# A change to a kernel

A Trainium2 kernel in raw Bass. Each change is traced through the code before it is run; then its result is given, and at the end why.

## The inputs

From the reference program:

~~~python
D_MODEL = 1024
BATCH = 1
SEQ = 512
DEPTH = 1
DEC_BATCH = 1
DEC_SEQ = 32
PAST_LEN = 256
CHUNK = 64
Q_BLOCK = 128
HEAD_DIM = 64
N_HEADS_A = 8
N_HEADS_B = 8
WIDTH_A = N_HEADS_A * HEAD_DIM
WIDTH_B = N_HEADS_B * HEAD_DIM
IDX_HEADS = 8
IDX_DIM = 64
TOPK_MAX = 256
ROPE_THETA = 500000.0
EPS = 1e-6
NEG_INF = -1e30
D_IN = 4 * WIDTH_A + IDX_HEADS * IDX_DIM + IDX_DIM + IDX_HEADS + 4 * WIDTH_B + 2 * D_MODEL
kernel_name = "dsa_stickbreaking_gated_hybrid_step"
_drawn_inputs = setup_inputs
def setup_inputs(seed: int = 0) -> dict:
    key = jax.random.key(seed)
    ks = jax.random.split(key, 16)
    nrm = lambda k, shape, scale: jax.random.normal(k, shape, jnp.float32) * scale
    return {
        "x_prompt": nrm(ks[0], (BATCH, SEQ, D_MODEL), 1.0),
        "x_sample": nrm(ks[1], (DEC_BATCH, DEC_SEQ, D_MODEL), 1.0),
        "cache_a_k": nrm(ks[2], (DEPTH, DEC_BATCH, PAST_LEN, N_HEADS_A, HEAD_DIM), 1.0),
        "cache_a_v": nrm(ks[3], (DEPTH, DEC_BATCH, PAST_LEN, N_HEADS_A, HEAD_DIM), 1.0),
        "cache_idx_k": nrm(ks[4], (DEPTH, DEC_BATCH, PAST_LEN, IDX_DIM), 1.0),
        "cache_b_k": nrm(ks[5], (DEPTH, DEC_BATCH, PAST_LEN, N_HEADS_B, HEAD_DIM), 1.0),
        "cache_b_v": nrm(ks[6], (DEPTH, DEC_BATCH, PAST_LEN, N_HEADS_B, HEAD_DIM), 1.0),
        "norm_g": 1.0 + nrm(ks[7], (DEPTH, D_MODEL), 0.02),
        "w_in": nrm(ks[8], (DEPTH, D_MODEL, D_IN), D_MODEL ** -0.5),
        "q_norm_g": 1.0 + nrm(ks[9], (DEPTH, HEAD_DIM), 0.02),
        "k_norm_g": 1.0 + nrm(ks[10], (DEPTH, HEAD_DIM), 0.02),
        "idx_k_norm_g": 1.0 + nrm(ks[11], (DEPTH, IDX_DIM), 0.02),
        "w_a_out": nrm(ks[12], (DEPTH, WIDTH_A, D_MODEL), WIDTH_A ** -0.5),
        "w_b_out": nrm(ks[13], (DEPTH, WIDTH_B, D_MODEL), WIDTH_B ** -0.5),
        "w_o": nrm(ks[14], (DEPTH, D_MODEL, D_MODEL), D_MODEL ** -0.5),
    }
def setup_inputs(seed=0):
    import zlib
    import numpy as np
    out = dict(_drawn_inputs(seed))
    spreads = {}
    factors = {'cache_b_k': 3.033, 'norm_g': 2.844, 'q_norm_g': 8.0, 'idx_k_norm_g': 2.759}
    for name, (base, spread) in spreads.items():
        noise = np.random.default_rng([zlib.crc32(name.encode()), seed]).standard_normal(out[name].shape)
        drawn = base * np.exp(spread * noise) if base else spread * noise
        out[name] = __import__('jax').numpy.asarray(drawn.astype(out[name].dtype))
    for name, factor in factors.items():
        out[name] = (out[name] * factor).astype(out[name].dtype)
    return out
~~~

## The kernel

This version passes the check below. Parts that the changes do not touch are left out, as marked.

~~~python
from contextlib import ExitStack
import numpy as np
import concourse.bass as bass
from concourse import mybir
F32 = mybir.dt.float32
F32R = mybir.dt.float32r
BF16 = mybir.dt.bfloat16
ALU = mybir.AluOpType
ACT = mybir.ActivationFunctionType
AX = mybir.AxisListType
P = 128
D = 1024
KC = D // P
SEQ, DEC, PAST = 512, 32, 256
NT = SEQ + DEC
HALF_NT = NT // 2
H, HD = 8, 64
PAIRS = H // 2
# ... lines 19 to 25 left out
EPS = 1e-6
# ... lines 27 to 38 left out
GB = GA + D
# ... lines 40 to 44 left out
PACK = 1280
KIND = {"vb": "tm", "ka": "tm", "qa": "tm", "va": "tm", "kb": "fm", "qb": "fm", "ub": "fm", "ua": "fm"}
COL = {"vb": VB, "kb": KB, "qb": QB, "ka": KA, "qa": QA, "va": VA, "ua": UA, "ub": UB}
UNITS = [(n, KIND[n[:2]]) for n in ("vb0", "vb1", "ka0", "ka1", "kb0", "kb1", "qb0", "qb1", "ub0", "qa0", "qa1", "ub1",
# ... lines 49 to 54 left out
for _d in range(D // P):
    UNITS += [(f"mix{_d}", "mix")]
    if _d + 3 < D // P:
        UNITS += [(f"gate{_d + 3}", "gate")]
UNITS += [(f"out{_o}", "out") for _o in range(D // UC)]
# ... lines 60 to 142 left out
def build(nc, x_kw_qi, cache_a_k, cache_a_v, cache_idx_k, cache_b_k, cache_b_v, q_norm_g, k_norm_g,
# ... lines 144 to 146 left out
    with ExitStack() as ctx:
# ... lines 148 to 150 left out
        def sb(name, cols, dt=F32):
            at = place[0]
            place[0] += (4 * cols + 31) // 32 * 32
            return sb_at(name, cols, dt, at)
        def sem(name):
            return ctx.enter_context(nc.semaphore(name))
        def by(c, ap):
            return ap.rearrange("p (c n) -> p c n", c=c)
        xhi = by(KC, sb("xhi", KC * NT, F32R)[:, :])
        xlo = by(KC, sb("xlo", KC * NT, F32R)[:, :])
        raw = by(2, sb("raw", 2 * KC * UC)[:, :])
        whi = by(2, sb("whi", 2 * KC * UC, F32R)[:, :])
        wlo = by(2, sb("wlo", 2 * KC * UC, F32R)[:, :])
        at_v = place[0]
        vals = by(7, sb("vals", 7 * W)[:, :])
        at_q = place[0]
        q_flat = sb("q_flat", H * NT)[:, :]
        qP = by(PAIRS, q_flat[:, 0:PAIRS * NT])
        suA = by(PAIRS, q_flat[:, PAIRS * NT:H * NT])
        at_k = place[0]
        kT = by(PAIRS, sb("kT", PAIRS * KEYS)[:, :])
        at_tm = place[0]
        tm = by(5, sb("tm", 5 * D)[:, :])
        at_wk = place[0]
        wk_flat = sb("wk", 5 * PACK)[:, :]
        wk = by(5, wk_flat)
        at_o = place[0]
        oT_flat = sb("oT", 2 * PAIRS * NT)[:, :]
        oT = by(2 * PAIRS, oT_flat)
        bias = sb("bias", PACK)[:, :]
        bias_s = sb("bias_s", SKEYS)[:, :]
        bias_r = sb("bias_r", SKEYS)[:, :]
        low_part = bias_r[:, 0:UC]
        square = sb("square", W)[:, :]
        rot = by(2, sb("rot", 2 * 2 * 9 * ROT)[:, :])
        ident = sb("ident", P)[:, :]
        silu_tmp = sb("silu_tmp", HALF_NT)[:, :]
        ident_b = sb("ident_b", P // 2)[:, :].bitcast(BF16)
        later = sb("later", P // 2)[:, :].bitcast(BF16)
        later_s = sb("later_s", DEC // 2)[:, :].bitcast(BF16)
# ... lines 191 to 200 stand in the diff
        nrs = by(5, sb("nrs", 5 * H)[:, :])
        wis = by(5, sb("wis", 5 * H)[:, :])
        wis_s = sb("wis_s", 8)[:, :]
        top = by(4, sb("top", 4 * 8)[:, :])
        mx = sb("mx", 8)[:, :]
        nmx = sb("nmx", 8)[:, :]
        esum = sb("esum", 8)[:, :]
        rsum = sb("rsum", 8)[:, :]
        assert place[0] <= nc.sbuf_usable_end, (place[0], nc.sbuf_usable_end)
        stages = [by(4, sb_at(f"stage{k}", 4 * CHUNK_COLS, F32, at)[:, :]) for k, at in enumerate((at_tm, at_wk))]
        fhi = by(KC, sb_at("fhi", KC * FIRST, F32R, at_v)[:, :])
        flo = by(KC, sb_at("flo", KC * FIRST, F32R, at_v + 4 * KC * FIRST)[:, :])
        assert at_v + 8 * KC * FIRST <= at_tm and 16 * CHUNK_COLS <= 16 * PACK
        x_square = by(4, oT_flat[:, 0:4 * NT])
# ... lines 215 to 221 stand in the diff
        iqS = by(H, iq_flat[:, H * SEQ:H * NT])
        iqS4 = by(2, iq_flat[:, H * SEQ:H * NT])
        ikT = by(2, sb_at("ikT", 2 * KEYS, F32R, at_k)[:, :])
        relus = by(4, wk_flat[:, 0:4 * SEQ])
        sig = wk_flat[:, 0:2048].rearrange("p (d r n) -> p d r n", d=2, r=2)
        rest = wk_flat[:, 2048:4096].rearrange("p (d r n) -> p d r n", d=2, r=2)
        aT = wk_flat[:, 4096:6144].rearrange("p (d r n) -> p d r n", d=2, r=2)
        suB = oT[:, 0:PAIRS, :]
        prob = wk_flat[:, 0:2048].rearrange("p (d r n) -> p d r n", d=2, r=2)
        probT = wk_flat[:, 2048:4096].rearrange("p (d r n) -> p d r n", d=2, r=2)
        gring = [by(2, wk_flat[:, c:c + 2 * NT]) for c in (4096, 4096 + 2 * NT, 0)]
        summed = by(2, wk_flat[:, 2 * NT:4 * NT])
        ohi = by(2 * PAIRS, sb_at("ohi", 2 * PAIRS * NT, F32R, at_tm)[:, :])
        olo = by(2 * PAIRS, sb_at("olo", 2 * PAIRS * NT, F32R, at_o)[:, :])
        mhi = by(KC, sb_at("mhi", KC * NT, F32R, at_v)[:, :])
        mlo = by(KC, sb_at("mlo", KC * NT, F32R, at_q + 4 * PAIRS * NT)[:, :])
        res = by(KC, sb_at("res", KC * NT, F32, at_tm)[:, :])
        assert at_v + 4 * KC * NT <= at_q + 4 * PAIRS * NT and at_q + 4 * PAIRS * NT + 4 * KC * NT <= at_tm
        PS = ctx.enter_context(nc.psum_tensor("PS", [P, 8 * 512], F32))
        ps = by(8, PS[:, :])
        flat = PS[:, :]
        x_in = [sem(f"x_in{c}") for c in range(KC)]
        f_in, x0_in, x_hi0 = sem("f_in"), sem("x0_in"), sem("x_hi0")
        raw_ready = [sem("raw_ready0"), sem("raw_ready1")]
        const_in, cache_i_in, cache_bk_in, cache_bv_in, cache_ak_in, cache_av_in, res_in = (
            sem(n) for n in ("const_in", "cache_i_in", "cache_bk_in", "cache_bv_in", "cache_ak_in", "cache_av_in",
# ... lines 248 to 259 stand in the diff
        item_done, item_hi, item_lo, item_out = (sem(n) for n in ("item_done", "item_hi", "item_lo", "item_out"))
        dot_done, relu_done, acc_done = (sem(n) for n in ("dot_done", "relu_done", "acc_done"))
        topk_step, bias_done, bias_rep = (sem(n) for n in ("topk_step", "bias_done", "bias_rep"))
        k_rows, q_rows = sem("k_rows"), sem("q_rows")
        squared, summed_up, rooted, neg_done = (sem(n) for n in ("squared", "summed_up", "rooted", "neg_done"))
        z_done, sig_done, scan_done, a_done, at_done, at_out, pv_done, pv_out = (
            sem(n) for n in ("z_done", "sig_done", "scan_done", "a_done", "at_done", "at_out", "pv_done", "pv_out"))
        lg_done, mx_done, e_done, p_done, pt_done, pt_out, av_done, av_out = (
            sem(n) for n in ("lg_done", "mx_done", "e_done", "p_done", "pt_done", "pt_out", "av_done", "av_out"))
        u_sig, o_hi, o_lo, q_turned = (sem(n) for n in ("u_sig", "o_hi", "o_lo", "q_turned"))
        gates_done, gates_sig, mix_done, mix_used, mixed, m_hi, m_lo = (
            sem(n) for n in ("gates_done", "gates_sig", "mix_done", "mix_used", "mixed", "m_hi", "m_lo"))
        y_done, y_out = sem("y_done"), sem("y_out")
        st_ki, st_kb, st_vb, st_ka, st_va, st_y = (sem(n) for n in ("st_ki", "st_kb", "st_vb", "st_ka", "st_va", "st_y"))
        act_chain, dve_chain, pool_chain = sem("act_chain"), sem("dve_chain"), sem("pool_chain")
        def wview(buf, uu):
            return by(2 * EC if UNITS[uu][1] == "mix" else KC, buf[:, uu % 2, 0:unit_cols(uu)])
        def rows_p(ap):
            ap = ap.rearrange("a b s h d -> (a b s) (h d)") if len(ap.shape) == 5 else ap.rearrange("a b s d -> (a b s) d")
            return ap.rearrange("(t p) n -> p t n", p=P)
        def rows_s(ap):
            return ap.rearrange("a b s h d -> (a b s) (h d)") if len(ap.shape) == 5 else ap.rearrange("a b s d -> (a b s) d")
        def halved(h):
            return slice(HALF_NT * h, HALF_NT * (h + 1))
        def stage(c):
            return stages[c // 4][:, c % 4, :]
        def x_of(c):
            return stage(c)[:, 1:FIRST_AT]
        def gain_of(c):
            return stage(c)[:, 0:1]
# ... lines 290 to 299 left out
        def _(sp):
# ... lines 301 to 312 left out
            load_unit("vb0")
# ... lines 314 to 361 left out
            for name, _ in UNITS[U["gate2"]:]:
                load_unit(name)
                if name == "out1":
                    sp.wait_ge(mix_done, D // P)
# ... lines 366 to 375 left out
        def _(pe):
# ... lines 377 to 379 left out
            for _ in range(12):
                pe.transpose(ps[:, 5, 0:P], ident, ident)
# ... lines 382 to 385 left out
                elif k == 1:
                    pe.wait_ge(x_lo, 1)
                else:
                    pe.wait_ge(f_lo, 1)
                for h in range(2):
                    if k == 0 and h == 1:
                        pe.wait_ge(x_hi, 1)
                    pe.matmul(ps[0:KW, 6 + h, 0:HALF_NT], fpart[b][:, 0, 0:KW], xpart[a][:, 0, halved(h)],
                              start=(k == 0), stop=False)
                    for t in (2 * h, 2 * h + 1):
                        t0, n = TILES[t]
                        pe.matmul(ps[:, t, :], xpart[a][:, 0, t0:t0 + n], fpart[b][:, 0, KW:FIRST],
                                  start=(k == 0), stop=False)
            pe.wait_ge(x_st, 1)
            for b in range(2):
                mm = pe.matmul(ps[0:2 * DEC, 4, :], xst[:, 0, :], fpart[b][:, 0, KW:FIRST], start=(b == 0), stop=False)
            mm.then_inc(chunk_done, 1)
            for c in range(1, KC):
                pe.wait_ge(x_lo, c + 1)
                pe.wait_ge(f_lo, c + 1)
                for h in range(2):
                    for k, (a, b) in enumerate(PASSES):
                        mm = pe.matmul(ps[0:KW, 6 + h, 0:HALF_NT], fpart[b][:, c, 0:KW], xpart[a][:, c, halved(h)],
# ... lines 409 to 437 stand in the diff
                                   start=False, stop=(c == KC - 1 and b == 1))
                mm.then_inc(chunk_done if c < KC - 1 else qi_done, 1)
            def group(g):
                uu, part = GROUPS[g]
                if g == FIRST_GROUP[uu]:
                    pe.wait_ge(w_lo, uu + 1)
                if g == PRE_B[2]:
                    pe.wait_ge(relu_done, len(DOTS))
                if bank_before(g) is not None:
                    group_out_wait(pe, bank_before(g))
                bank = ps[:, BANK[g], :]
                if UNITS[uu][1] == "tm" and part == 4:
                    if uu == 0:
                        pe.wait_ge(x_st, KC + 1)
                    for c in range(KC):
                        for b in range(2):
                            mm = pe.matmul(bank[0:2 * DEC, 0:UC], xst[:, c, :], wview(wpart[b], uu)[:, c, :],
                                           start=(c + b == 0), stop=(c + b == KC))
                    mm.then_inc(group_done, 1)
                    return
                k = 0
                for c in range(KC):
                    if g == 0:
                        pe.wait_ge(xn_lo, c + 1)
                    for a, b in PASSES:
                        w = wview(wpart[b], uu)[:, c, :]
                        if UNITS[uu][1] == "tm":
                            t0, n = TILES[part]
                            out, lhsT, rhs = bank[0:n, 0:UC], xpart[a][:, c, t0:t0 + n], w
                        else:
                            f, h = part
                            out, lhsT, rhs = bank[:, 0:HALF_NT], w[:, P * f:P * f + P], xpart[a][:, c, halved(h)]
                        mm = pe.matmul(out, lhsT, rhs, start=(k == 0), stop=(k == 23))
                        k += 1
                mm.then_inc(group_done, 1)
            def unit(name):
                for g in groups_of(name):
                    group(g)
            pe.wait_ge(kw_raw_out, 2)
            pe.wait_ge(rb_out, 2)
            for t, (t0, n) in enumerate(TILES):
                last = pe.transpose(ps[0:n, 5, KW * t:KW * t + KW], kw_raw[:, t0:t0 + n], ident[0:KW, 0:KW])
            last.then_inc(kw_tr, 1)
            for g in groups_of("vb0"):
                group(g)
            def item(n):
                kind, p = ITEMS[n]
                if n - 6 >= I_ITEMS.stop:
                    pe.wait_ge(item_out, n - 6 - I_ITEMS.stop + 1)
                bank = ps[:, ITEM_BANK[n], :]
                src = {"ik": 5 * P, "ak": W + P * p, "iq": P * p, "aq": P * p}
                if kind in src:
                    for t in range(4):
                        last = pe.transpose(bank[:, P * t:P * t + P], tm[:, t, src[kind]:src[kind] + P], ident)
                else:
                    cols = {"is": [P * q for q in range(PAIRS)] + [5 * P], "ks": [W + P * q for q in range(PAIRS)],
                            "qs": [P * q for q in range(PAIRS)]}[kind]
                    for k, c in enumerate(cols):
                        last = pe.transpose(bank[:, DEC * k:DEC * k + DEC], tm[0:DEC, 4, c:c + P], ident[0:DEC, 0:DEC])
                last.then_inc(item_done, 1)
            pe.wait_ge(i_rows, 1)
            pe.wait_ge(qi_out, 5)
            for n in I_ITEMS:
                item(n)
            for g in groups_of("vb1")[:4]:
                group(g)
# ... lines 504 to 551 left out
            def turn(t, src, ready, out_ready, done):
# ... lines 553 to 556 left out
                for r in range(2):
                    pr = src[:, t % 2, r, :]
                    if t < len(STEPS):
                        for i in blocks:
                            for j in range(i + 1):
                                o, c = turned_at(blocks, i, j), BLOCK_COL[i] + P * j
                                last = pe.transpose(ps[:, 4 + r, o:o + P], pr[:, c:c + P], ident)
                    else:
                        for b in range(3):
                            kn = P if b < 2 else DEC
                            last = pe.transpose(ps[0:kn, 4 + r, P * b:P * b + P], pr[:, P * b:P * b + kn], ident)
# ... lines 568 to 650 left out
            def gate(d, f, halves=(0, 1)):
# ... lines 652 to 656 left out
                for h in halves:
# ... lines 658 to 663 left out
                if halves[-1] == 1:
# ... lines 665 to 688 left out
            def mix(d):
# ... lines 690 to 695 left out
                elif MIX_BANK[d] == 0:
                    pe.wait_ge(gates_sig, gates_sigmoid(D // P - 1, 1))
# ... lines 698 to 709 left out
            for d in range(D // P):
                mix(d)
                if d + EARLY_GATES + 1 < D // P:
# ... lines 713 to 722 left out
            pe.wait_ge(mix_used, D // P - 1)
            pe.wait_ge(m_lo, D // P - 1)
# ... lines 725 to 727 left out
            pe.wait_ge(m_lo, D // P)
            for g in range(3):
                out_group(g, [KC - 1]).then_inc(y_done, 1)
            pe.wait_ge(mix_used, D // P)
# ... lines 732 to 738 left out
        def _(act):
            chain = [0]
            def link(ins):
                chain[0] += 1
                ins.then_inc(act_chain, 1)
                act.wait_ge(act_chain, chain[0])
            def w_high(name):
# ... lines 746 to 756 left out
                    else:
                        act.wait_ge(y_done, 4 * (int(d) + 1))
                n = unit_cols(uu)
                act.activation(whi[:, uu % 2, 0:n], raw[:, uu % 2, 0:n], ACT.Copy).then_inc(w_hi, 1)
            act.dma_start(first_of(0), x_kw_qi[0][:, FIRST_AT:CHUNK_COLS]).then_inc(f_in, 16)
            act.wait_ge(const_ready, 2)
            act.activation(mx[:, 0:2], unity, ACT.Square)
            for c in range(KC):
                if c == 0:
                    act.wait_ge(x0_in, 16)
                    act.activation(xhi[:, 0, halved(0)], x_of(0)[:, halved(0)], ACT.Copy, scale=gain_of(0)).then_inc(x_hi0, 1)
                act.wait_ge(x_in[c], 16)
                if c >= SUM_FIRST:
                    act.wait_ge(x_added, c - 3)
                    act.activation(x_square[:, c % 4, :], x_of(c), ACT.Square).then_inc(x_sq, 1)
                if c == 0:
                    act.activation(xhi[:, 0, halved(1)], x_of(0)[:, halved(1)], ACT.Copy, scale=gain_of(0)).then_inc(x_hi, 1)
                else:
                    act.activation(xhi[:, c, :], x_of(c), ACT.Copy, scale=gain_of(c)).then_inc(x_hi, 1)
                if c >= 1:
                    act.activation(fhi[:, c, :], first_of(c), ACT.Copy).then_inc(f_hi, 1)
                if c < SUM_FIRST:
                    if c >= 4:
                        act.wait_ge(x_added, c - 3)
# ... lines 781 to 794 stand in the diff
                    act.wait_ge(chunk_done, c + 1)
                else:
# ... lines 797 to 802 stand in the diff
                act.activation(kw_raw[:, halved(h)], ps[0:KW, 6 + h, 0:HALF_NT], ACT.Copy).then_inc(kw_raw_out, 1)
            normed_high(KC - 1)
            act.wait_ge(x_rs, 1)
            act.wait_ge(kw_tr, 1)
            act.wait_ge(xn_lo, 4)
            for t, (t0, n) in enumerate(TILES):
                last = act.activation(tm[0:n, t, W:W + KW], ps[0:n, 5, KW * t:KW * t + KW], ACT.Copy, scale=xrs[0:n, t:t + 1])
            last.then_inc(kw_out, 1)
            for t, (t0, n) in enumerate(TILES):
                act.wait_ge(qi_done, t + 1)
                if t == 4:
                    act.activation(qi_low, ps[DEC:2 * DEC, 4, :], ACT.Copy, scale=xrs[DEC:2 * DEC, 4:5])
                act.activation(tm[0:n, t, 0:W], ps[0:n, t, :], ACT.Copy, scale=xrs[0:n, t:t + 1]).then_inc(qi_out, 1)
            def evacuate(g):
                uu, part = GROUPS[g]
                name = UNITS[uu][0]
                act.wait_ge(group_done, g + 1)
                bank = ps[:, BANK[g], :]
                if UNITS[uu][1] == "fm":
                    f, h = part
                    dst = (kT if name[0] == "k" else qP)[:, 2 * int(name[2]) + f, halved(h)]
                    act.activation(dst, bank[:, 0:HALF_NT], ACT.Copy,
                                   scale=1.0 if name[0] == "k" else HD ** -0.5).then_inc(group_act, 1)
                    return
# ... lines 827 to 837 left out
                ins = act.activation(dst, bank[0:n, 0:UC], ACT.Copy)
                if t == 4:
# ... lines 840 to 842 left out
                    ins = act.activation(low_part[0:DEC, :], bank[DEC:2 * DEC, 0:UC], ACT.Copy)
# ... lines 844 to 859 left out
            for g in groups_of("vb0"):
                evacuate(g)
            w_high("ka0")
            for n in I_ITEMS:
# ... lines 864 to 866 left out
                if kind == "iq":
                    act.activation(iqT[0:HD, 2 * p, :], bank[0:HD, :], ACT.Copy)
                    ins = act.activation(iqT[HD:P, 2 * p + 1, :], bank[HD:P, :], ACT.Copy)
                elif kind == "ik":
                    ins = act.activation(ikT[:, 0, 0:SEQ], bank, ACT.Copy)
                else:
                    v = by(PAIRS, bank[:, 0:PAIRS * DEC])
                    act.activation(iqS[0:HD, 0:H:2, :], v[0:HD], ACT.Copy)
                    act.activation(iqS[HD:P, 1:H:2, :], v[HD:P], ACT.Copy)
                    ins = act.activation(ikT[:, 0, SEQ + PAST:KEYS], bank[:, PAIRS * DEC:PAIRS * DEC + DEC], ACT.Copy)
# ... lines 877 to 880 left out
            act.activation(ikT[:, 0, SEQ:SEQ + PAST], past_i, ACT.Copy).then_inc(item_hi, 1)
# ... lines 882 to 911 left out
            def turned(t, dst, done, used, out):
# ... lines 913 to 916 left out
                if t < len(STEPS):
                    n = turned_cols(t)
                    last = act.activation(dst[:, :, 0:n], ps[:, 4:6, 0:n], ACT.Copy)
                else:
                    act.activation(dst[:, :, 0:256], ps[:, 4:6, 0:256], ACT.Copy)
                    last = act.activation(dst[0:DEC, :, 256:384], ps[0:DEC, 4:6, 256:384], ACT.Copy)
# ... lines 923 to 936 left out
            def item(n):
# ... lines 938 to 942 left out
                if kind == "aq":
                    ins = act.activation(qP[:, p, 0:SEQ], bank, ACT.Copy)
                elif kind == "ak":
                    ins = act.activation(kT[:, p, 0:SEQ], bank, ACT.Copy)
                elif kind == "qs":
                    ins = act.activation(qP[:, :, SEQ:NT], by(PAIRS, bank[:, 0:PAIRS * DEC]), ACT.Copy)
                else:
                    ins = act.activation(kT[:, :, SEQ + PAST:KEYS], by(PAIRS, bank[:, 0:PAIRS * DEC]), ACT.Copy)
# ... lines 951 to 957 left out
            act.activation(esum[:, 0:2], unity, ACT.Exp)
# ... lines 959 to 961 left out
            def exps(t):
# ... lines 963 to 966 left out
                for r in range(2):
                    for i in step_blocks(t):
                        o, n = (0, SKEYS) if i == "s" else (BLOCK_COL[i], n_keys(i))
                        pr = prob[:, t % 2, r, o:o + n]
                        last = act.activation(pr, pr, ACT.Exp, bias=nmx[:, k:k + 1], accum_out=esum[:, k:k + 1])
                        k += 1
                last.then_inc(e_done, 1)
            def high_b(c):
                act.wait_ge(pv_out, 5)
                act.activation(ohi[:, PAIRS + c, :], oT[:, PAIRS + c, :], ACT.Copy).then_inc(o_hi, 1)
            def high_a(c):
                if c < PAIRS:
                    act.wait_ge(av_out, c + 1)
                    act.activation(ohi[:, c, 0:SEQ], oT[:, c, 0:SEQ], ACT.Copy).then_inc(o_hi, 1)
                else:
                    act.wait_ge(av_out, PAIRS + 1)
                    act.activation(ohi[:, 0:PAIRS, SEQ:NT], oT[:, 0:PAIRS, SEQ:NT], ACT.Copy).then_inc(o_hi, 1)
            act.wait_ge(st_ka, 32)
            for t in range(N_STEPS + 2):
# ... lines 986 to 990 left out
                if t == N_STEPS:
                    act.activation(top[:, 0, 0:2], unity, ACT.Sigmoid)
# ... lines 993 to 1015 left out
            for d in range(D // P):
                if d + EARLY_GATES < D // P:
                    if d + EARLY_GATES + 1 < D // P:
# ... lines 1019 to 1025 left out
                act.activation(mhi[:, d, :], summed[:, d % 2, :], ACT.Copy).then_inc(m_hi, 1)
# ... lines 1027 to 1032 left out
            for o in range(2, D // UC):
                w_high(f"out{o}")
        @block.vector
        def _(dve):
            chain = [0]
            def link(ins):
                chain[0] += 1
                ins.then_inc(dve_chain, 1)
                dve.wait_ge(dve_chain, chain[0])
            def w_low(name):
                uu = U[name]
                dve.wait_ge(w_hi, uu + 1)
                n = unit_cols(uu)
                dve.tensor_tensor(wlo[:, uu % 2, 0:n], raw[:, uu % 2, 0:n], whi[:, uu % 2, 0:n].bitcast(F32),
                                  ALU.subtract).then_inc(w_lo, 1)
            def x_low(c):
# ... lines 1049 to 1052 left out
                dve.wait_ge(x_hi, c + 1)
                dve.scalar_tensor_tensor(xlo[:, c, :], x_of(c), gain_of(c), xhi[:, c, :].bitcast(F32),
                                         ALU.mult, ALU.subtract).then_inc(x_lo, 1)
                if c == 0:
                    dve.wait_ge(f_hi0, 1)
                else:
                    dve.wait_ge(f_hi, c)
                dve.tensor_tensor(flo[:, c, :], first_of(c), fhi[:, c, :].bitcast(F32), ALU.subtract).then_inc(f_lo, 1)
            def x_sums(c):
                dve.wait_ge(x_sq, c + 1)
                if c == 0:
                    dve.tensor_copy(x_sum[:, 0:NT], x_square[:, 0, :]).then_inc(x_added, 1)
                else:
                    dve.wait_ge(x_added, c)
                    last = dve.tensor_tensor(x_sum[:, 0:NT], x_sum[:, 0:NT], x_square[:, c % 4, :], ALU.add)
                    if c < KC - 1:
                        last.then_inc(x_added, 1)
                    else:
                        link(last)
                        dve.tensor_copy(x_sum[:, NT:NT + DEC], x_sum[:, SEQ:NT]).then_inc(x_added, 1)
            for c in range(KC):
                if c >= SUM_FIRST:
                    x_sums(c)
                x_low(c)
# ... lines 1077 to 1090 stand in the diff
                    scaled(c + 1)
                dve.wait_ge(xn_hi, c + 1)
                dve.tensor_tensor(xlo[:, c, :], x_of(c), xhi[:, c, :].bitcast(F32), ALU.subtract).then_inc(xn_lo, 1)
            w_low("vb1")
            dve.wait_ge(const_in, 64)
            def rotate(x, tt):
                n, T, nh = x.shape[0], x.shape[1], x.shape[2]
                a = rot[0:n, 0, 0:T * nh * ROT].rearrange("p (t h r) -> p t h r", t=T, h=nh)
                b = rot[0:n, 1, 0:T * nh * ROT].rearrange("p (t h r) -> p t h r", t=T, h=nh)
                def table(c0, c1):
                    return rope[0:n, tt, c0:c1].unsqueeze(2).to_broadcast([n, T, nh, c1 - c0])
                dve.tensor_tensor(a, x[:, :, :, 0:ROT], table(0, ROT), ALU.mult)
                dve.tensor_tensor(b[:, :, :, 0:HR], x[:, :, :, HR:ROT], table(ROT, ROT + HR), ALU.mult)
                link(dve.tensor_tensor(b[:, :, :, HR:ROT], x[:, :, :, 0:HR], table(ROT + HR, 2 * ROT), ALU.mult))
                link(dve.tensor_tensor(x[:, :, :, 0:ROT], a, b, ALU.add))
            def heads(n, t0, t1, c, nh):
                return tm[0:n, t0:t1, c:c + HD * nh].rearrange("p t (h d) -> p t h d", h=nh)
            dve.wait_ge(kw_out, 1)
            dve.tensor_scalar(wis[:, 0:4, :], tm[:, 0:4, W + HD:W + KW], float(H) ** -0.5, None, ALU.mult)
            link(dve.tensor_scalar(wis[0:DEC, 4:5, :], tm[0:DEC, 4:5, W + HD:W + KW], float(H) ** -0.5, None, ALU.mult))
            for t, (t0, n) in enumerate(TILES):
                ki = tm[0:n, t, W:W + HD]
                last = dve.tensor_tensor_reduce(square[0:n, HD * t:HD * t + HD], ki, ki, 1.0, 0.0, ALU.mult, ALU.add,
                                                nss[0:n, t, 0:1])
            last.then_inc(ki_ss, 1)
            dve.wait_ge(ki_rs, 1)
            for t, (t0, n) in enumerate(TILES):
                ki = tm[0:n, t, W:W + HD]
                last = dve.scalar_tensor_tensor(ki, ki, nrs[0:n, t, 0:1], gk[0:n, 2, :], ALU.mult, ALU.mult)
            link(last)
# ... lines 1121 to 1129 left out
            w_low("ka0")
# ... lines 1131 to 1152 left out
            link(last)
            def evacuate(g):
# ... lines 1155 to 1160 left out
                else:
                    dve.wait_ge(u_sig, U_GROUPS.index(g) + 1)
                    su = suA if name[1] == "a" else suB
                    ins = dve.tensor_tensor(su[:, 2 * int(name[2]) + f, halved(h)], bank, silu_tmp, ALU.mult)
# ... lines 1165 to 1168 left out
            def unit_next(g):
                if g is not None and g == LAST_GROUP[GROUPS[g][0]]:
                    w_low(UNITS[GROUPS[g][0] + 2][0])
            def scores(b):
                return bias_s[0:DEC, :] if b == "s" else bias[:, QOFF[b]:QOFF[b] + n_keys(b)]
# ... lines 1174 to 1196 left out
            def topk_end():
                assert rounds_done == ROUNDS
                dve.wait_ge(topk_step, steps[0])
                for b in SCORED:
                    last = dve.tensor_scalar(scores(b), scores(b), 0.9 * TAKEN, NEG, ALU.is_gt, ALU.mult)
# ... lines 1202 to 1210 left out
            for n, (h, b) in enumerate(DOTS):
                dve.wait_ge(relu_done, n + 1)
                if b == "s":
                    for k in range(4):
                        at = slice(DEC * k, DEC * k + DEC)
                        r, w = relus[at, n % 4, 0:SKEYS], wis_s[at, h // 4:h // 4 + 1]
                        if h + k == 0:
                            ins = dve.tensor_scalar(scores(b), r, w, None, ALU.mult)
                        else:
                            if k == 0:
                                dve.wait_ge(acc_done, n)
                            ins = dve.scalar_tensor_tensor(scores(b), r, w, scores(b), ALU.mult, ALU.add)
                        if k < 3:
                            link(ins)
# ... lines 1225 to 1227 left out
                if h == 0:
                    dve.tensor_scalar(scores(b), r, w, None, ALU.mult).then_inc(acc_done, 1)
                else:
                    dve.wait_ge(acc_done, n)
                    dve.scalar_tensor_tensor(scores(b), r, w, scores(b), ALU.mult, ALU.add).then_inc(acc_done, 1)
                if h == H - 1:
                    dve.wait_ge(acc_done, n + 1)
                    if b == 3:
                        link(dve.memset(scores(3)[0:CHUNK, n_keys(3) - CHUNK:n_keys(3)], NEG))
# ... lines 1237 to 1243 left out
            link(dve.memset(bias[:, QOFF[0]:QOFF[0] + P], 0.0))
            link(dve.memset(bias[0:CHUNK, QOFF[0] + CHUNK:QOFF[0] + P], NEG))
            def mean_squares(t, k):
# ... lines 1247 to 1250 left out
                link(dve.tensor_reduce(nss[0:n, t, :], squares[k % 2][0:n, :].rearrange("p (h d) -> p h d", h=H), AX.X, ALU.add))
                dve.tensor_scalar(nss[0:n, t, :], nss[0:n, t, :], 1.0 / HD, EPS, ALU.mult, ALU.add).then_inc(summed_up, 1)
            def half_heads(n, t0, t1, c, half):
                return heads(n, t0, t1, c + half * W // 2, 4)
            def norm_scale(c, half):
                for n, t0, t1 in ((P, 0, 4), (DEC, 4, 5)):
                    v = half_heads(n, t0, t1, c, half)
                    root = nrs[0:n, t0:t1, 4 * half:4 * half + 4].unsqueeze(3).to_broadcast([n, t1 - t0, 4, HD])
                    last = dve.tensor_tensor(v, v, root, ALU.mult)
                link(last)
            def norm_gain(c, half, a):
                for n, t0, t1 in ((P, 0, 4), (DEC, 4, 5)):
                    v = half_heads(n, t0, t1, c, half)
                    gain = gk[0:n, a, :].unsqueeze(1).unsqueeze(1).to_broadcast([n, t1 - t0, 4, HD])
                    last = dve.tensor_tensor(v, v, gain, ALU.mult)
                link(last)
# ... lines 1267 to 1285 left out
            def scan(t):
                dve.wait_ge(neg_done, t + 1)
                for r in range(2):
                    parts = [(0, SKEYS)] if t == len(STEPS) else [(BLOCK_COL[i], n_keys(i)) for i in STEPS[t][1]]
                    for o, n in parts:
                        v = rest[:, t % 2, r, o:o + n][:, ::-1]
                        last = dve.tensor_tensor_scan(v, v, v, 1.0, ALU.mult, ALU.min)
                last.then_inc(scan_done, 1)
            def weighed(n, done, out, c0, su):
                dve.wait_ge(done, 3 * n + 3 if n < PAIRS else N_STEPS)
                group_out_wait(dve, U_GROUPS[(0 if c0 else 2 * PAIRS) + (2 * n + 2 if n < PAIRS else 2 * PAIRS) - 1])
                if n < PAIRS:
                    ins = dve.tensor_tensor(oT[:, c0 + n, 0:SEQ], ps[:, 6, :], su[:, n, 0:SEQ], ALU.mult)
                else:
                    ins = dve.tensor_tensor(oT[:, c0:c0 + PAIRS, SEQ:NT], by(PAIRS, ps[:, 6, 0:PAIRS * DEC]),
                                            su[:, :, SEQ:NT], ALU.mult)
# ... lines 1302 to 1334 left out
            def masked(t):
# ... lines 1336 to 1341 left out
                for r in range(2):
                    for i in step_blocks(t):
                        if i == "s":
                            o, n, mask = 0, SKEYS, bias_r
                        else:
                            o, n, mask = BLOCK_COL[i], n_keys(i), bias[:, QOFF[i]:QOFF[i] + n_keys(i)]
                        last = dve.tensor_tensor_reduce(prob[:, t % 2, r, o:o + n], ps[:, bank + r, o:o + n], mask, 1.0, -3e38,
                                                        ALU.add, ALU.max, mx[:, k:k + 1])
                        k += 1
                link(last)
                k0 = 4 * (t % 2)
                dve.tensor_scalar(nmx[:, k0:k], mx[:, k0:k], -1.0, None, ALU.mult).then_inc(mx_done, 1)
            def normed(t):
# ... lines 1355 to 1357 left out
                link(dve.reciprocal(rsum[:, k:k + 2 * len(blocks)], esum[:, k:k + 2 * len(blocks)]))
                for r in range(2):
                    for i in blocks:
                        o, n = (0, SKEYS) if i == "s" else (BLOCK_COL[i], n_keys(i))
                        pr = prob[:, t % 2, r, o:o + n]
                        last = dve.tensor_scalar(pr, pr, rsum[:, k:k + 1], None, ALU.mult)
# ... lines 1364 to 1390 left out
            for d in range(D // P):
                if d + EARLY_GATES < D // P:
                    if d + EARLY_GATES + 1 < D // P:
                        w_low(f"gate{d + EARLY_GATES + 1}")
                    else:
                        w_low("mix6")
                dve.wait_ge(mix_done, d + 1)
                dve.wait_ge(gates_sig, gates_sigmoid(d, 1))
                for f in range(2):
                    v = by(2, gring[d % 3][:, f, :])
                    last = dve.tensor_tensor(v, v, ps[:, MIX_BANK[d] + 2 * f:MIX_BANK[d] + 2 * f + 2, 0:HALF_NT], ALU.mult)
# ... lines 1402 to 1405 left out
                dve.tensor_tensor(summed[:, d % 2, :], gring[d % 3][:, 0, :], gring[d % 3][:, 1, :], ALU.add).then_inc(mixed, 1)
                if d == 6:
                    w_low("out0")
                dve.wait_ge(m_hi, d + 1)
                dve.tensor_tensor(mlo[:, d, :], summed[:, d % 2, :], mhi[:, d, :].bitcast(F32), ALU.subtract).then_inc(m_lo, 1)
                if d <= 4:
                    w_low(f"mix{d + 1}")
                elif d != 6:
                    w_low({5: "mix7", 7: "out1"}[d])
            dve.wait_ge(res_in, 16)
            for g in range(2 * KC):
                e, h = divmod(g, 2)
                dve.wait_ge(y_done, g + 1)
                v = res[:, e, halved(h)]
                dve.tensor_tensor(v, v, ps[:, g % 8, 0:HALF_NT], ALU.add).then_inc(y_out, 1)
                if g % 4 == 3 and g // 4 + 2 < D // UC:
                    w_low(f"out{g // 4 + 2}")
        @block.gpsimd
        def _(pool):
            chain = [0]
            def link(ins):
                chain[0] += 1
                ins.then_inc(pool_chain, 1)
                pool.wait_ge(pool_chain, chain[0])
# ... lines 1430 to 1436 stand in the diff
            def inverse_root(out, sums, cols):
                link(pool.tensor_scalar(sums, sums, 1.0 / HD, EPS, ALU.mult, ALU.add))
                return pool.tensor_tensor(out, sums, halves[0:sums.shape[0], 0:cols], ALU.pow)
            for c in range(KC):
                pool.wait_ge(x_lo, c + 1)
                pool.tensor_copy(xst[:, c, 0:DEC], xhi[:, c, SEQ:NT].bitcast(F32))
# ... lines 1443 to 1450 stand in the diff
            pool.wait_ge(ki_ss, 1)
            inverse_root(nrs[:, 0:5, 0], nss[:, 0:5, 0], 5).then_inc(ki_rs, 1)
            pool.wait_ge(qi_out, 5)
            pool.tensor_tensor(tm[0:DEC, 4, 0:W], tm[0:DEC, 4, 0:W], qi_low, ALU.add).then_inc(qi_rows, 1)
            link(pool.tensor_copy(ident_b, ident))
            pool.memset(later_s, NEG)
            link(pool.memset(later, NEG))
            for p in range(PAIRS):
                v = later_s[DEC * p:DEC * p + DEC, :]
                link(pool.affine_select(v, v, [[1, DEC]], ALU.is_ge, 0.0, base=0, channel_multiplier=-1))
            pool.affine_select(later, later, [[1, P]], ALU.is_ge, 0.0, base=0, channel_multiplier=-1).then_inc(const_ready, 1)
            def add_sample(name):
                group_out_wait(pool, LAST_GROUP[U[name]])
                c = UC * int(name[2])
                if name[0] == "v":
                    dst = vals[0:DEC, 6, c:c + UC]
                else:
                    c += W if name[:2] == "ka" else 0
                    dst = tm[0:DEC, 4, c:c + UC]
                pool.tensor_tensor(dst, dst, low_part[0:DEC, :], ALU.add).then_inc(sample_rows, 1)
            add_sample("vb0")
            def weights(t):
                pool.wait_ge(scan_done, t + 1)
# ... lines 1474 to 1476 left out
                pool.tensor_tensor(v, v, rest[:, t % 2, :, 1:n], ALU.mult).then_inc(a_done, 1)
# ... lines 1478 to 1481 left out
            def roots(k):
# ... lines 1483 to 1485 left out
                pool.tensor_tensor(nrs[0:n, t, :], nss[0:n, t, :], halves[0:n, 0:H], ALU.pow).then_inc(rooted, 1)
# ... lines 1487 to 1520 left out
def laid_out(inputs):
    w_in, w_a, w_b, w_o = (np.asarray(inputs[n])[0] for n in ("w_in", "w_a_out", "w_b_out", "w_o"))
    tokens = np.concatenate([np.asarray(inputs["x_prompt"])[0], np.asarray(inputs["x_sample"])[0]], axis=0)
    gains = np.asarray(inputs["norm_g"]).reshape(D, 1)
# ... lines 1525 to 1540 left out
    mixes = [by_partition(np.concatenate([w[:, P * d:P * d + P] for w in (w_a, w_b)], axis=0)) for d in range(D // P)]
    return {"x_kw_qi": first.reshape(KC, P, CHUNK_COLS), "w_units": np.stack(units).reshape(len(units), P, KC * UC),
            "w_mixes": np.stack(mixes).reshape(D // P, P, 2 * EC * P), "rope_const": rope_tables(),
            "cache_a_k": keys("cache_a_k"), "cache_b_k": keys("cache_b_k"),
            "cache_idx_k": np.concatenate([index_keys, index_keys], axis=0)}
def kernel(**inputs):
# ... lines 1547 to 1565 left out
    y = np.asarray(outs[0]).transpose(1, 0, 2).reshape(D, NT).T
# ... lines 1567 to 1571 left out
~~~

## The check

Each version is built for the chip and then run in the instruction-level simulator with its race detector on. The run must end, and the outputs must be finite and agree with the reference within bounds. A version can fail by a data race, a semaphore race, a deadlock, NaN or inf, wrong values, a read of memory that it has not written, or a refusal by the build. The simulator fills memory that was never written with NaN and refuses most reads of bytes that still belong to an earlier tile. The race detector takes semaphore waits and drains, with what follows from them, as order. Queue order serves between TensorE's matmuls and transposes, except in the row-tile case below; on another engine it does not order a compute instruction's write after an earlier compute instruction's read, whatever the distance. It also counts as data races, when nothing orders them, two engines on one PSUM bank and 32-partition quadrant, reads included; two matmuls from different row tiles of one tiling mode into one bank and quadrant; and two Pool instructions in which different Q7 cores both read or both write the same 16 partitions, the cores being counted from each operand's start partition. A wait on an engine's compute instruction covers its earlier compute instructions. Most reads of SBUF or PSUM bytes last written under another tensor's name are refused, padding included.

## Change 1, to the kernel above

~~~diff
--- before.py
+++ after.py
@@ -191,10 +191,9 @@
         xst = by(KC, sb("xst", KC * 2 * DEC, F32R)[:, :])
         rope = by(5, sb("rope", 5 * 32)[:, :])
         gk = by(3, sb("gk", 3 * HD)[:, :])
-        xss = sb("xss", 8)[:, :]
         xrs = sb("xrs", 8)[:, :]
         unity = sb("unity", 2)[:, :]
-        rB = sb("rB", NT)[:, :]
+        rB = sb("rB", NT + DEC)[:, :]
         squares = [square, rB[:, 0:W]]
         halves = sb("halves", 5 * H)[:, :]
         nss = by(5, sb("nss", 5 * H)[:, :])
@@ -215,7 +214,8 @@
         x_sum = oT_flat[:, 4 * NT:5 * NT + DEC]
         kw_raw = oT_flat[0:KW, 5 * NT + DEC:6 * NT + DEC]
         qi_low = oT_flat[0:DEC, 6 * NT + DEC:6 * NT + DEC + W]
-        r_wide = by(5, oT_flat[:, 0:5 * P])
+        mean = bias[:, 0:P]
+        x_var, x_guess, x_step = (oT_flat[:, k * (NT + DEC):(k + 1) * (NT + DEC)] for k in range(3))
         past_i = oT_flat[:, 7 * NT + DEC:7 * NT + DEC + PAST]
         iq_flat = sb_at("iq_flat", H * NT, F32R, at_q)[:, :]
         iqT = by(H, iq_flat[:, 0:H * SEQ])
@@ -248,12 +248,13 @@
                              "res_in"))
         w_hi, w_lo, const_ready = (sem(n) for n in ("w_hi", "w_lo", "const_ready"))
         x_sq, x_added, x_ss, x_mean, x_rs = (sem(n) for n in ("x_sq", "x_added", "x_ss", "x_mean", "x_rs"))
+        x_root, x_turned = sem("x_root"), sem("x_turned")
         x_hi, x_lo, f_hi, f_lo, x_st = (sem(n) for n in ("x_hi", "x_lo", "f_hi", "f_lo", "x_st"))
         f_hi0, chunk_done, xs_scaled, xn_hi, xn_lo = (
             sem(n) for n in ("f_hi0", "chunk_done", "xs_scaled", "xn_hi", "xn_lo"))
         kw_done, kw_raw_out, qi_done, qi_out, qi_rows = (
             sem(n) for n in ("kw_done", "kw_raw_out", "qi_done", "qi_out", "qi_rows"))
-        r_wide_ready, rb_done, rb_out = (sem(n) for n in ("r_wide_ready", "rb_done", "rb_out"))
+        rb_out = sem("rb_out")
         sample_rows, group_done, group_act, group_dve = (
             sem(n) for n in ("sample_rows", "group_done", "group_act", "group_dve"))
         kw_tr, kw_out, ki_ss, ki_rs, i_rows = (sem(n) for n in ("kw_tr", "kw_out", "ki_ss", "ki_rs", "i_rows"))
@@ -409,29 +410,25 @@
                                        start=False, stop=(c == KC - 1 and k == 2))
                     if c == KC - 1:
                         mm.then_inc(kw_done, 1)
-                if c == 5:
-                    pe.wait_ge(r_wide_ready, 2)
+                if c == 6:
                     pe.wait_ge(rb_out, 1)
-                    for t in range(4):
-                        last = pe.matmul(ps[:, 5, P * t:P * t + P], r_wide[:, t, :], ident, start=True, stop=True)
-                    last.then_inc(rb_done, 1)
+                    for tt in range(5):
+                        s0, m = (P * tt, P) if tt < 4 else (SEQ, 2 * DEC)
+                        last = pe.matmul(ps[0:m, 5, 2 * tt:2 * tt + 2], rB[:, s0:s0 + m], ident[:, 0:2],
+                                         start=True, stop=True)
+                    last.then_inc(x_turned, 1)
                 if c == 4:
                     pe.wait_ge(x_added, KC)
-                    for tt in range(5):
-                        s0, m = (P * tt, P) if tt < 4 else (SEQ, 2 * DEC)
-                        ss = pe.matmul(ps[0:m, 5, 2 * tt:2 * tt + 2], x_sum[:, s0:s0 + m], unity,
-                                       start=True, stop=True)
-                    ss.then_inc(x_ss, 1)
+                    pe.matmul(ps[:, 5, 0:2 * DEC], mean, x_sum[:, SEQ:NT + DEC], start=True, stop=True).then_inc(x_ss, 1)
                 for t, (t0, n) in enumerate(TILES[0:4]):
                     for k, (a, b) in enumerate(PASSES):
                         mm = pe.matmul(ps[:, t, :], xpart[a][:, c, t0:t0 + n], fpart[b][:, c, KW:FIRST],
                                        start=False, stop=(c == KC - 1 and k == 2))
                     if c == KC - 1:
                         mm.then_inc(qi_done, 1)
-                    if c == 4 and t == 3:
-                        pe.wait_ge(r_wide_ready, 1)
-                        pe.matmul(ps[:, 5, 0:DEC], r_wide[0:DEC, 4, :], ident[0:DEC, 0:DEC], start=True,
-                                  stop=True).then_inc(rb_done, 1)
+                    if c == 4 and t == 0:
+                        pe.wait_ge(x_mean, 1)
+                        pe.matmul(ps[:, 5, :], mean, x_sum[:, 0:SEQ], start=True, stop=True).then_inc(x_ss, 1)
                 pe.wait_ge(x_st, c + 1)
                 for b in range(2):
                     mm = pe.matmul(ps[0:2 * DEC, 4, :], xst[:, c, :], fpart[b][:, c, KW:FIRST],
@@ -781,14 +778,9 @@
                     act.activation(x_square[:, c % 4, :], x_of(c), ACT.Square).then_inc(x_sq, 1)
             w_high("vb0")
             w_high("vb1")
-            act.wait_ge(x_rs, 1)
-            act.activation(r_wide[0:DEC, 4, :], xrs[0:DEC, 4:5].to_broadcast([DEC, P]), ACT.Copy).then_inc(r_wide_ready, 1)
-            act.activation(r_wide[:, 0:4, :], xrs[:, 0:4].unsqueeze(2).to_broadcast([P, 4, P]),
-                           ACT.Copy).then_inc(r_wide_ready, 1)
-            act.wait_ge(rb_done, 1)
-            act.activation(rB[:, SEQ:NT], ps[:, 5, 0:DEC], ACT.Copy).then_inc(rb_out, 1)
-            act.wait_ge(rb_done, 2)
-            act.activation(rB[:, 0:SEQ], ps[:, 5, :], ACT.Copy).then_inc(rb_out, 1)
+            act.activation(mx[:, 0:2], unity, ACT.Sqrt)
+            act.wait_ge(x_mean, 2)
+            act.activation(x_step, x_var, ACT.Sqrt).then_inc(x_root, 1)
             def normed_high(c):
                 act.wait_ge(xs_scaled, c + 1)
                 if c < KC - 1:
@@ -797,6 +789,10 @@
                     act.wait_ge(qi_done, 5)
                 act.activation(xhi[:, c, :], x_of(c), ACT.Copy).then_inc(xn_hi, 1)
             for c in range(KC - 1):
+                if c == 5:
+                    act.wait_ge(x_turned, 1)
+                    act.activation(xrs[:, 0:4], ps[:, 5, 0:8:2], ACT.Copy)
+                    act.activation(xrs[0:2 * DEC, 4:5], ps[0:2 * DEC, 5, 8:9], ACT.Copy).then_inc(x_rs, 1)
                 normed_high(c)
             for h in range(2):
                 act.wait_ge(kw_done, h + 1)
@@ -1077,14 +1073,20 @@
                 if c < SUM_FIRST:
                     x_sums(c)
             dve.wait_ge(x_ss, 1)
+            dve.tensor_scalar(x_var[:, SEQ:NT + DEC], ps[:, 5, 0:2 * DEC], EPS, None, ALU.add).then_inc(x_mean, 1)
+            dve.wait_ge(x_ss, 2)
+            dve.tensor_scalar(x_var[:, 0:SEQ], ps[:, 5, :], EPS, None, ALU.add).then_inc(x_mean, 1)
+            dve.wait_ge(x_root, 1)
+            link(dve.reciprocal(x_guess, x_step))
+            link(dve.tensor_tensor(x_step, x_guess, x_guess, ALU.mult))
+            link(dve.tensor_tensor(x_step, x_step, x_var, ALU.mult))
+            link(dve.tensor_scalar(x_step, x_step, -0.5, 1.5, ALU.mult, ALU.add))
+            dve.tensor_tensor(rB, x_guess, x_step, ALU.mult).then_inc(rb_out, 1)
+            w_low("vb0")
+            dve.wait_ge(rb_out, 1)
             dve.wait_ge(const_ready, 4)
-            dve.tensor_scalar(xss[:, 0:4], ps[:, 5, 0:8:2], 1.0 / D, EPS, ALU.mult, ALU.add)
-            dve.tensor_scalar(xss[0:2 * DEC, 4:5], ps[0:2 * DEC, 5, 8:9], 1.0 / D, EPS, ALU.mult, ALU.add).then_inc(x_mean, 1)
-            dve.wait_ge(x_rs, 1)
-            w_low("vb0")
-            dve.wait_ge(rb_out, 2)
             def scaled(c):
-                dve.scalar_tensor_tensor(x_of(c), x_of(c), gain_of(c), rB, ALU.mult, ALU.mult).then_inc(xs_scaled, 1)
+                dve.scalar_tensor_tensor(x_of(c), x_of(c), gain_of(c), rB[:, 0:NT], ALU.mult, ALU.mult).then_inc(xs_scaled, 1)
             scaled(0)
             for c in range(KC):
                 if c + 1 < KC:
@@ -1430,7 +1432,7 @@
             pool.memset(ident, 0.0).then_inc(const_ready, 1)
             pool.memset(unity, 1.0).then_inc(const_ready, 1)
             pool.memset(halves, -0.5)
-            pool.memset(xss, 1.0)
+            pool.memset(mean, 1.0 / D)
             pool.memset(nss, 1.0)
             pool.wait_ge(const_ready, 2)
             pool.affine_select(ident, ident, [[-1, P]], ALU.not_equal, 1.0, base=0, channel_multiplier=1).then_inc(const_ready, 1)
@@ -1443,8 +1445,6 @@
                 pool.tensor_copy(xst[:, c, DEC:2 * DEC], xlo[:, c, SEQ:NT].bitcast(F32)).then_inc(x_st, 1)
             pool.wait_ge(const_in, 64)
             pool.tensor_scalar(gk[:, 0, :], gk[:, 0, :], HD ** -0.5, 0.0, ALU.mult, ALU.add).then_inc(const_ready, 1)
-            pool.wait_ge(x_mean, 1)
-            pool.tensor_tensor(xrs[:, 0:5], xss[:, 0:5], halves[:, 0:5], ALU.pow).then_inc(x_rs, 1)
             pool.wait_ge(xn_lo, KC)
             pool.tensor_copy(xst[:, :, 0:DEC], xhi[:, :, SEQ:NT].bitcast(F32))
             pool.tensor_copy(xst[:, :, DEC:2 * DEC], xlo[:, :, SEQ:NT].bitcast(F32)).then_inc(x_st, 1)
~~~

### Trace

1. Hunks in order.
 - SBUF: `xss` goes; `rB` grows from 544 to 576 columns.
 - Views: `r_wide` goes. `mean` is `bias[:, 0:P]`. `x_var`, `x_guess`, `x_step` are `oT_flat` columns 0:576, 576:1152, 1152:1728.
 - Semaphores: `x_root` and `x_turned` are added, `r_wide_ready` and `rb_done` removed; `rb_out` is declared alone.
 - PE: at c == 4 two matmuls with `mean` go into bank 5, each incrementing `x_ss`. At c == 6, five small matmuls turn `rB` into bank 5 and increment `x_turned`.
 - ACT: the `r_wide` and `rB` writes go. It takes Sqrt of `x_var` into `x_step`, and copies `xrs` from bank 5 at c == 5.
 - DVE: two `x_var` writes, a Newton step, then one `rB` write with `.then_inc(rb_out, 1)`. Its wait drops from `rb_out` 2 to 1, and `scaled` uses `rB[:, 0:NT]`.
 - Pool: memset of `mean` replaces memset of `xss`; the `pow` that made `xrs` goes.

2. Who fills `mean` before PE reads it? Pool's `pool.memset(mean, 1.0 / D)` stands ahead of its `xst` copies. PE passes `pe.wait_ge(x_st, 1)` before c == 1, and that increment comes from a later Pool instruction, so the memset is covered. The later DVE memsets of `bias` follow the dot phase, far behind these matmuls.

3. Do the new scratch views hit live data? `x_square` is columns 0:2176 and `x_sum` is 2176:2752, while `x_step` ends at 1728, so `x_sum` is clear. `x_square` was last read by DVE in `x_sums(7)`. PE waits `x_added` 8 before raising `x_ss`, and DVE waits `x_ss` 1 before it writes `x_var`. That chain orders the overwrite, which DVE queue order alone would not. All these views lie in tensor `oT`, so no name changes.

4. Bank 5, first trip: PE writes columns 0:64 and raises `x_ss` to 1. DVE reads 0:64 and raises `x_mean` to 1. PE at c == 4, t == 0 waits `x_mean` 1, writes columns 0:512 and raises `x_ss` to 2. DVE waits 2, reads, and raises `x_mean` to 2. PE next writes bank 5 at c == 6 behind `pe.wait_ge(rb_out, 1)`, which follows `x_root`, itself behind `x_mean` 2. No two engines meet in the bank.

5. Arithmetic: each output partition holds the sum over 128 partitions of `x_sum` times 1/1024, the mean square of a token, and EPS is added next. With v the variance and g = 1/sqrt(v), the links compute g*g, times v, then -0.5 and +1.5, then times g. That is one Newton step for the inverse root. Each dependent op is separated by `link`, and the first one by `x_root`. Values are right.

6. The turn at c == 6: `rB[:, s0:s0 + m]` as stationary and `ident[:, 0:2]` as moving give out[j, 0] = rB[0, s0 + j]. For tt = 4, s0 = 512 and m = 64 end at 576, the new width of `rB`; its last 32 columns come from `x_sum[:, NT:NT + DEC]`, which DVE wrote. The Trainium skill's PSUM page says a `first_mm` matmul clears bits and not data, so the five column pairs survive each other.

7. ACT and `xrs`: ACT reads `ps[:, 5, 0:8:2]` after `x_turned` 1 and increments `x_rs`, and waits `x_rs` 1 before using `xrs` as scale. Five of its normed chunks precede this, needing `chunk_done` at most 5 and DVE's `scaled`. PE reaches c == 6 without needing any of them. `mx[:, 0:2]` is rewritten by ACT after it has waited `x_added`, whose DVE side waited `x_sq`, so the first write is done. No cycle here.

8. Removed increments and the waits that go with them. `r_wide_ready` and `rb_done` waits are all removed in the printed lines. `x_mean` on Pool is gone with its wait. `rb_out` had two increments, both on ACT: `act.activation(rB[:, SEQ:NT], ...)` and `act.activation(rB[:, 0:SEQ], ...)`. Both are deleted, and one replaces them: `dve.tensor_tensor(rB, x_guess, x_step, ALU.mult).then_inc(rb_out, 1)`. Which waits remain? PE at c == 6 asks 1, DVE asks 1. Then in the unchanged PE code, after `pe.wait_ge(kw_raw_out, 2)`, stands `pe.wait_ge(rb_out, 2)`.

9. Is that line touched? The PE hunk ends around the `x_st` wait inside the chunk loop. The line sits after `unit` and before the `kw_raw` transposes into bank 5, outside every hunk. The DVE `rB` write is not in a loop, so `rb_out` rises 0 to 1 and stays there. No other printed line increments it, and lines left out are untouched by the change.

10. Consequence: PE finishes the c = 7 chunk, `kw_raw_out` reaches 2, and PE stops at `rb_out` 2. `kw_tr` is never raised. ACT raises `xn_hi` 8 in `normed_high(KC - 1)`, then stops at `act.wait_ge(kw_tr, 1)`. DVE stops at `dve.wait_ge(kw_out, 1)` and Pool at `ki_ss`. Nothing left can raise `rb_out`.

11. Remaining places: `squares` still slices `rB[:, 0:W]`, inside the tensor. Space grows by only 32 columns less `xss`. `pool.memset(nss, 1.0)` is unaffected. DVE's `const_ready` 4 comes from Pool's `gk` scaling, which waits only for `const_in` and `x_lo`.

12. Weighing: the data paths, bank 5 order and new arithmetic hold, with no race found before the stop. The stale `pe.wait_ge(rb_out, 2)` against a single increment stops PE on every schedule. The forecast is that the run will hang at the `kw_raw` transposes.

Verdict before the run: it deadlocks (chance of passing: 3 in 100).

### Result

The version deadlocked.

~~~text
DeadlockException: Deadlock detected!
simulate(): machine quiescent with 39 timeline(s) still parked — deadlock:
  core 0 I-129: parked on SemWait { wait: SyncWait { sync_type: semaphore, id: 121, ant_name: Some("w_lo"), wait_mode: sem_ge_imm, wait_value: Some(3), wait_reg: None }, receive_overhead_ns: 0 }
  core 0 I-4709: parked on SemWait { wait: SyncWait { sync_type: semaphore, id: 150, ant_name: Some("kw_tr"), wait_mode: sem_ge_imm, wait_value: Some(1), wait_reg: None }, receive_overhead_ns: 4 }
  core 0 I-474: parked on SemWait { wait: SyncWait { sync_type: semaphore, id: 145, ant_name: Some("rb_out"), wait_mode: sem_ge_imm, wait_value: Some(2), wait_reg: None }, receive_overhead_ns: 29 }
  core 0 I-5523: parked on SemWait { wait: SyncWait { sync_type: semaphore, id: 151, ant_name: Some("kw_out"), wait_mode: sem_ge_imm, wait_value: Some(1), wait_reg: None }, receive_overhead_ns: 7 }
[cut]
~~~

## Trying a fix

Steps 8 to 10 found it: I-474, parked on `rb_out` at 2, is PE's stale wait; I-4709 (`kw_tr`) and I-5523 (`kw_out`) are ACT and DVE stopped behind it. The message is cut. Bank 5's last reader now raises `x_rs`, so PE should wait for that.

~~~diff
--- before.py
+++ after.py
@@ -472,5 +472,5 @@
                     group(g)
             pe.wait_ge(kw_raw_out, 2)
-            pe.wait_ge(rb_out, 2)
+            pe.wait_ge(x_rs, 1)
             for t, (t0, n) in enumerate(TILES):
                 last = pe.transpose(ps[0:n, 5, KW * t:KW * t + KW], kw_raw[:, t0:t0 + n], ident[0:KW, 0:KW])
~~~

ACT raises `x_rs` once, after both `xrs` copies from bank 5. Those need only `x_turned`, which PE raised at c == 6, so no cycle forms, and the `kw_raw` transposes follow the last read of the bank. PE already took `rb_out` 1 at c == 6. No space or count changes. The remaining risk is a fault hidden past the stop, such as Newton rounding that shifts a top-k choice; it looks small. Chance of passing: 88 in 100.

The patched version passed the check.

The pass confirms a cure: the wait can now be met, though the patched version was not run on a chip. It gives up no part of the change. Its order is not new: ACT's `xrs` copies precede its `kw_raw` copies, so `pe.wait_ge(kw_raw_out, 2)` already covered them. The forecast's "need only `x_turned`" is false: five `normed_high` calls come first on ACT, each waiting for `xs_scaled`.

## Why change 1 failed

The rule comes from the code's own counts: a wait above the total of all increments never ends. Before the change ACT raised `rb_out` twice, once after each copy out of bank 5, so a wait for 2 was met and also ordered those reads before the transposes. A chip would hang too; the Trainium skill's page on debugging hangs lists unsatisfiable semaphore waits as a cause.

The trace in hindsight. Step 8 decided it by listing the removed increments of `rb_out` against its remaining waits; step 9 found that wait outside every hunk, and step 10 held as well. Two details are false, both harmless. Step 2 says that the later DVE memsets of `bias` follow the dot phase, but the one on `scores(3)`, a slice of `bias`, stands inside the loop over `DOTS`, which also writes scores to `bias`; DVE passes `dve.wait_ge(x_ss, 2)`, and so both matmuls with `mean`, before that loop. Step 11 says the `gk` scaling "waits only for `const_in` and `x_lo`", but Pool also passes `pool.wait_ge(const_ready, 2)` first, met by its own two memsets. Step 9 leaned on the left-out lines having no increment of `rb_out`. The patched version, with only this wait changed, passes, which bears out the trace on the bank 5 order, the scratch views over `x_square`, the `mean` operand and the Newton arithmetic, as far as the check sees.

To carry over. When a change alters how many times a semaphore is raised, recount every wait on it through the whole kernel, including those far outside the edited hunks, against the new total.
